# A change to a kernel

A Trainium2 kernel in raw Bass. Each change is traced through the code before it is run; then its result is given, and at the end why.

## The inputs

From the reference program:

~~~python
D_MODEL = 1024
BATCH = 1
SEQ = 512
DEPTH = 2
N_MIXERS = 2
MIX_WIDTH = D_MODEL
X_WIDTH = D_MODEL // 4
N_X_HEADS = 4
X_HEAD_DIM = X_WIDTH // N_X_HEADS
SEQ_MIX_WIDTH = MIX_WIDTH - X_WIDTH
LIN_HEAD_DIM = 128
N_LIN_HEADS = SEQ_MIX_WIDTH // LIN_HEAD_DIM
CONV_WIDTH = 4
CHUNK = 64
SB_HEAD_DIM = 64
N_SB_HEADS = SEQ_MIX_WIDTH // SB_HEAD_DIM
SB_BLOCK = 128
N_MEM = 256
D_FF = 4 * D_MODEL
EPS = 1e-6
N_A_LAYERS = (DEPTH + 1) // 2
N_B_LAYERS = DEPTH // 2
IN_A = 4 * SEQ_MIX_WIDTH + 2 * N_LIN_HEADS + X_WIDTH
IN_B = 3 * SEQ_MIX_WIDTH + X_WIDTH
DEPTH_2 = 1
HG_HEADS = 8
HG_DK = 128
HG_DV = D_MODEL // HG_HEADS
HG_KW = HG_HEADS * HG_DK
HG_VW = HG_HEADS * HG_DV
HG_CHUNK = 32
CONV_WIDTH_2 = D_MODEL
CONV_K = 31
IN_SIZES = (HG_KW, HG_KW, HG_VW, HG_VW, CONV_WIDTH_2, CONV_WIDTH_2, D_MODEL, D_MODEL)
IN_SPLITS = tuple(int(s) for s in np.cumsum(IN_SIZES)[:-1])
N_IN = sum(IN_SIZES)
PEER_HEADS = 8
PEER_NKEYS = 128
PEER_EXPERTS = PEER_NKEYS * PEER_NKEYS
def setup_inputs(seed=0):
    out = dict(first_inputs(seed))
    for name, value in second_inputs(seed + 1).items():
        if name != "x":
            out[name + "_2"] = value
    return out
def setup_inputs(seed=0):
    import zlib
    import numpy as np
    out = dict(_drawn_inputs(seed))
    spreads = {}
    factors = {'mem_norm': 3.521,
     'dt_bias_a': 8.0,
     'ada_b_2': 7.698,
     'norm1_g_2': 8.0,
     'lb_logits_2': 3.765,
     'hg_norm_g_2': 8.0,
     'conv_b_2': 64.0,
     'conv_ln_g_2': 64.0,
     'conv_ln_b_2': 64.0,
     'norm2_g_2': 40.023,
     'final_g_2': 7.812}
    for name, (base, spread) in spreads.items():
        noise = np.random.default_rng([zlib.crc32(name.encode()), seed]).standard_normal(out[name].shape)
        drawn = base * np.exp(spread * noise) if base else spread * noise
        out[name] = jnp.asarray(drawn.astype(out[name].dtype))
    for name, factor in factors.items():
        out[name] = (out[name] * factor).astype(out[name].dtype)
    return out
~~~

## The kernel

This version passes the check below. Parts that the changes do not touch are left out, as marked.

~~~python
from contextlib import ExitStack
import concourse.bass as bass
from concourse import mybir
F32 = mybir.dt.float32
F32R = mybir.dt.float32r
U32 = mybir.dt.uint32
ALU = mybir.AluOpType
ACT = mybir.ActivationFunctionType
AX_X = mybir.AxisListType.X
P = 128
SEQ = 512
D = 1024
DT = D // P
TT = SEQ // P
DEPTH = 2
XW = D // 4
XT = XW // P
XH = 4
XD = XW // XH
# ... lines 20 to 25 stand in the diff
NMEM = 256
FF = 4 * D
FT = FF // P
# ... lines 29 to 38 left out
UNIT_N = 256
# ... lines 40 to 63 left out
        self.sem, self.n, self.bank, self.use = sem, n, bank, use
# ... lines 65 to 67 left out
        self.slot, self.load, self.before = slot, load, before
        self.then, self.split, self.own, self.high, self.space = None, None, None, None, None
def build(nc, a, out):
    ctx = ExitStack()
    with ctx:
        def sb(name, shape, dt=F32):
            return ctx.enter_context(nc.sbuf_tensor(name, shape, dt))
        def sem(name):
            return ctx.enter_context(nc.semaphore(name))
# ... lines 77 to 80 left out
        H = sb("normed", [P, DT, SEQ])
        with nc.sbuf_tensor("split_branch", [P, DT, SEQ], F32R) as split_Y:
            pass
        Y = sb("branch", [P, DT, SEQ])
        ARENA = 24960
        with nc.sbuf_tensor("split_arena", [P, ARENA], F32R) as split_arena:
            pass
        arena = sb("arena", [P, ARENA])
        ident = sb("ident", [P, P])
        ones = sb("ones", [P, P])
        neg_ones = sb("neg_ones", [P, P])
        neg_tri = sb("neg_tri", [P, P])
        causal = sb("causal", [P, P])
# ... lines 94 to 100 left out
        c_col = sb("silu_c", [P, DT])
        lb = sb("lower_bound", [P, 2, DT])
        eps = sb("eps", [P, 1])
        tok = sb("token_scalars", [P, 6, TT * LH])
        memk = sb("mem_keys", [P, DEPTH, XT, NMEM])
# ... lines 106 to 112 stand in the diff
        at = 0
        for name, n in VROWS:
            voff[name] = at
# ... lines 116 to 119 left out
        def region(off, tiles, width=SEQ):
            return arena[:, off:off + tiles * width].rearrange("p (t n) -> p t n", n=width)
        landed = [sem(f"weights_landed{i}") for i in range(RING)]
        half_done = sem("half_unit_done")
        row_done = sem("row_summed")
        psum_full = sem("psum_full")
        bank_out = [sem(f"bank_read{i}") for i in range(8)]
# ... lines 127 to 130 left out
        act_chain = sem("act_step")
        dve_chain = sem("dve_step")
# ... lines 133 to 136 left out
        def aux(bank):
            count["aux"] += 1
            uses[bank] += 1
            return Tile(psum_full, count["aux"], bank, uses[bank])
        slot_units = [[] for _ in range(RING)]
        def unit(src, cols=UNIT_N, slot=None):
            slot = len(units) % RING if slot is None else slot
            held = slot_units[slot]
            u = Unit(len(units), src, cols, slot, len(held) + 1, held[-1] if held else None)
            held.append(u)
            units.append(u)
            return u
        def half_tile(u, half, bank):
            uses[bank] += 1
            return Tile(half_done, 2 * u.u + half + 1, bank, uses[bank])
# ... lines 152 to 155 left out
        ada_units, ada_tiles = [], []
# ... lines 157 to 176 left out
        def plan_memory(l, ada):
# ... lines 178 to 184 left out
            key_tiles.append([half_tile(uk, h, h) for h in range(2)])
            value_tiles.append([half_tile(uv, h, 2 + h) for h in range(2)])
# ... lines 187 to 198 stand in the diff
                u.split = split_halves[0]
                split_halves[0] += 2
# ... lines 201 to 239 left out
        for i in range(4 * LH):
            if i == 2 * LH:
                plan_memory(1, True)
            if i % 2 == 0:
# ... lines 244 to 253 stand in the diff
                elif what in ("turn0", "turn1"):
                    cross[0]["turn"][x].append(aux(7 if what == "turn0" else 4))
                elif what == "out":
# ... lines 257 to 476 left out
        gate_f = region(3 * LH * SEQ, LH)
        intra_f = region(4 * LH * SEQ, LH)
# ... lines 479 to 486 stand in the diff
        state = Y[:, 0:2, :].rearrange("p a (h e) -> p (a h) e", e=P)
        conv_pad = Y[:, :, :].rearrange("p a n -> p (a n)")[:, 0:4 * (SEQ + CONV_A - 1)].rearrange(
            "p (i n) -> p i n", i=4)
        prob_of = [x.rearrange("p a (b m) -> p (a b) m", m=NMEM) for x in (gate_f[:, 0:2, :], region(6 * LH * SEQ - 2 * SEQ, 2))]
        prob_t_of = [gate_f[:, 2:4, :], region(A_SMALL, 2)]
# ... lines 492 to 499 stand in the diff
        kdec_tok = tok[:, 3, :].rearrange("p (h n) -> p h n", n=TT)
        chunk_decay = tok[:, 4, :].rearrange("p (h n) -> p h n", n=TT)
        soft = sb("softmax_rows", [P, 4, TT])
        def split_region(off, tiles, width=SEQ):
            return split_arena[:, off:off + tiles * width].rearrange("p (t n) -> p t n", n=width)
# ... lines 505 to 539 left out
        mem_n = region(2 * LH * SEQ, DT, NMEM)
# ... lines 541 to 607 left out
        conv_ready = sem("conv_ready")
        silu_ready = sem("silu_ready")
        tap_copied = sem("conv_tile_copied")
# ... lines 611 to 617 stand in the diff
        hs_ready = sem("head_square_ready")
        hr_ready = sem("head_rstd_ready")
        hn_out = sem("head_norm_ready")
# ... lines 621 to 683 left out
        gates_act = sem("gate_logs_ready")
        tok_exp = sem("token_decay_ready")
        def full(eng, t):
            eng.wait_ge(t.sem, t.n)
        def have(eng, t):
            eng.wait_ge(bank_out[t.bank], t.use)
# ... lines 690 to 693 left out
        def free(pe, t):
            if t.use > 1:
                pe.wait_ge(bank_out[t.bank], t.use - 1)
        class Chain:
# ... lines 698 to 703 left out
            def link(self, ins):
                self.eng.wait_ge(self.s, self.mark(ins))
            def wait(self, n):
                self.eng.wait_ge(self.s, n)
        def bc_mid(ap, n):
            return ap.unsqueeze(1).to_broadcast([ap.shape[0], n, ap.shape[1]])
# ... lines 710 to 715 left out
        def blk(ap, n):
            return ap[:, n * P:(n + 1) * P]
# ... lines 718 to 794 left out
        def _(pool):
# ... lines 796 to 883 left out
            pool.wait_ge(half_done, 2 * (wide_units[-1].u + 1))
# ... lines 885 to 914 left out
            for r in range(NROW):
# ... lines 916 to 921 left out
                elif slot_of[r] >= 8:
                    pool.wait_ge(half_done, 2 * (rest_units[PH - 3].u + 1))
                elif slot_of[r] >= 6:
                    pool.wait_ge(half_done, 2 * (first_units[slot_of[r] - 4].u + 1))
# ... lines 926 to 929 left out
        def _(pe):
            nrm = [0]
            def norm_sum(t, width=SEQ, sq=None):
                i = nrm[0]
                nrm[0] += 1
                free(pe, t)
                for k in range(DT):
                    pe.wait_ge(sq_ready, DT * i + k + 1)
                    m = pe.matmul(psum[t.bank][:, 0:width], ones[:], sqb[:, k % 2, 0:width] if sq is None else sq[:, k, :],
                                  start=k == 0, stop=k == DT - 1)
                    if k == DT - 1:
                        m.then_inc(psum_full, 1)
# ... lines 942 to 957 stand in the diff
            def project(us, tiles, rhs, width=SEQ, ready=None):
                for j, u in enumerate(us):
                    pe.wait_ge(landed[u.slot], 16 * u.load)
                    for h in range(2):
                        product(u, h, tiles[2 * j + h], rhs, width, ready if j == 0 and h == 0 else None)
                    modulation(u.then)
            def product(u, h, t, rhs, width=SEQ, ready=None):
# ... lines 965 to 969 left out
                m.then_inc(half_done, 1)
            def modulation(u):
# ... lines 972 to 978 left out
                for h in range(2):
                    pe.matmul(psum[t.bank][:, c + h:c + h + 1], mod_part[u.layer][:, u.ada % 2, h * P:(h + 1) * P], ones[:, 0:1],
                              start=True, stop=True).then_inc(half_done, 1)
            pre = [0]
            def normed(k):
                pe.wait_ge(norm_out, DT * pre[0] + k + 1)
            def turn(t, parts):
                free(pe, t)
                at = 0
                for src in parts:
                    r, c = src.shape
                    m = pe.transpose(psum[t.bank][0:c, at:at + r], src, ident[0:r, 0:r])
                    at += r
                m.then_inc(psum_full, 1)
            def cross_scores(l, x):
                r = slice((x % 2) * XD, (x % 2) * XD + XD)
                for b in range(2):
# ... lines 996 to 1001 left out
                    m.then_inc(psum_full, 1)
# ... lines 1003 to 1005 left out
            def cross_value(l, x):
# ... lines 1007 to 1013 left out
                m.then_inc(psum_full, 1)
# ... lines 1015 to 1033 left out
            def split_product(u, h, w, t, a_hi, a_lo, ready=None, order=range(DT)):
# ... lines 1035 to 1038 left out
                m.then_inc(half_done, 1)
            def split_first(us, w, tiles, a_hi, a_lo, ready, order=range(DT), part=slice(0, DT)):
                for i, k in list(enumerate(order))[part]:
                    ready(i)
                    for j, t in enumerate(tiles):
# ... lines 1044 to 1049 left out
                        if i == DT - 1:
                            m.then_inc(half_done, 1)
# ... lines 1052 to 1061 left out
            def mlp(l):
# ... lines 1063 to 1066 left out
                def quarter(i, first):
# ... lines 1068 to 1075 left out
                    for k in range(DT):
                        pe.wait_ge(up_ready, i * QT + (FT * l + k + 1))
                        for h, t in enumerate(m["down_tiles"][0:2]):
# ... lines 1079 to 1081 left out
                            if k == DT - 1:
                                x.then_inc(half_done, 1)
# ... lines 1084 to 1089 left out
                    quarter(i, 0)
                total_sum(m["post"], H, 2)
            normed_x = [H[:, k, :] for k in range(DT)]
# ... lines 1093 to 1102 stand in the diff
                        m = pe.matmul(psum[t.bank][:, 0:XW], mem_n[:, k, n * P:(n + 1) * P], block_of(uv, k, 0, XW),
                                      start=k == 0, stop=k == DT - 1)
# ... lines 1105 to 1136 stand in the diff
                    free(pe, t)
                    pe.wait_ge(hs_ready, i + 1)
                    pe.matmul(psum[t.bank][:], ones[:], l2_sq[i % L2_GROUP], start=True, stop=True).then_inc(psum_full, 1)
            for t in memq_tiles[0]:
# ... lines 1141 to 1143 left out
            for i, t in enumerate(qkv_tiles):
                u = qkv_units[i // 2]
                if i == 2 * LH:
                    memory_keys(1)
                    memory_values(1)
                pe.wait_ge(split_ready, u.split + i % 2 + 1)
                free(pe, t)
                split_product(u, i % 2, column_w, t, high_in[0], each(split_H),
# ... lines 1152 to 1176 stand in the diff
                    for t, rhs in ((kk, k_f), (qk, q_f)):
                        free(pe, t)
                        for n in range(TT):
                            m = pe.matmul(blk(psum[t.bank], n), blk(k_f[:, h, :], n), blk(rhs[:, h, :], n), start=True,
# ... lines 1181 to 1187 stand in the diff
                        t = d["X"][lv][j]
                        free(pe, t)
                        pe.wait_ge(lvl_ready, (g * LEVELS + lv) * GH + j + 1)
                        for n in range(TT):
                            m = pe.matmul(blk(psum[t.bank], n), blk(B_t[j], n), blk(T_t[j], n) if lv else ident[:],
                                          start=True, stop=True)
                        m.then_inc(psum_full, 1)
                    if not lv:
                        continue
                    for j in range(GH):
# ... lines 1198 to 1202 left out
                        if lv < LEVELS - 1:
# ... lines 1204 to 1206 left out
                            m.then_inc(psum_full, 1)
                        for n in range(TT):
                            m = pe.matmul(blk(psum[t.bank], n), blk(X_t[j], n), blk(U_t[j], n), start=True, stop=True)
                        m.then_inc(psum_full, 1)
# ... lines 1211 to 1213 left out
                for j, h in enumerate(heads):
# ... lines 1215 to 1220 left out
                    m.then_inc(psum_full, 1)
# ... lines 1222 to 1226 left out
                    m.then_inc(psum_full, 1)
# ... lines 1228 to 1230 left out
            for n, st in enumerate(scan):
                for g in range(2):
                    if n:
# ... lines 1234 to 1239 left out
                        m.then_inc(psum_full, 1)
# ... lines 1241 to 1501 left out
            def first_half(j, h):
# ... lines 1503 to 1511 left out
                m.then_inc(half_done, 1)
            def first_head():
# ... lines 1514 to 1517 left out
                for k in range(DT):
                    normed(k)
                    for h, t in enumerate(first_tiles[0]):
                        m = pe.matmul(blk(psum[t.bank], 0), block_of(u, k, h * P), H[:, k, 0:P], start=k == 0, stop=k == DT - 1)
                        if k == DT - 1:
                            m.then_inc(half_done, 1)
# ... lines 1524 to 1537 left out
            for i in range(NGRP):
# ... lines 1539 to 1547 left out
                if i == gain_at:
                    for x, t in enumerate(gain_turns):
# ... lines 1550 to 1554 left out
                        m.then_inc(psum_full, 1)
                if i in x_turn_at:
                    n = x_turn_at[i]
                    for x, t in enumerate(x_turns[n]):
                        turn(t, [blk(X[:, 4 * x + j, :], n) for j in range(4)])
        @block.scalar
# ... lines 1561 to 1568 stand in the diff
            def norm_scale(t, src, ready, width=SEQ, sq=None):
                for k in range(DT):
                    ready(act, k)
                    if k >= 2 and sq is None:
# ... lines 1573 to 1578 left out
            def norm_factor(t, width=SEQ, scale=1.0 / D, i=0):
                full(act, t)
                act.activation(rstd[:, i, 0:width], psum[t.bank][:, 0:width], ACT.Ln, bias=eps[:, 0:1],
                               scale=scale).then_inc(bank_out[t.bank], 1)
                have(act, t)
                act.activation(rstd[:, i, 0:width], rstd[:, i, 0:width], ACT.Exp, scale=-0.5).then_inc(rstd_ready, 1)
            def head_scale(tiles, base, src, scale, ready=None, tail=None):
                def finish(i):
# ... lines 1587 to 1590 left out
                    act.activation(rstd[:, i % 2, :], psum[t.bank][:], ACT.Ln, bias=eps[:, 0:1],
                                   scale=scale).then_inc(bank_out[t.bank], 1)
                    have(act, t)
                    act.activation(rstd[:, i % 2, :], rstd[:, i % 2, :], ACT.Exp, scale=-0.5).then_inc(hr_ready, 1)
# ... lines 1595 to 1606 left out
            def take(t, dst, func=ACT.Copy, width=SEQ, rows=slice(0, P)):
                full(act, t)
                act.activation(dst, psum[t.bank][rows, 0:width], func).then_inc(bank_out[t.bank], 1)
            def cross_exp(l, x):
                for b in range(2):
                    t = cross[l]["sc"][x][b]
                    act.wait_ge(neg_max, 2 * (XH * l + x) + b + 1)
                    for n in range(2):
                        m = act.activation(prob_of[l][:, 2 * b + n, :], psum[t.bank][:, n * NMEM:(n + 1) * NMEM], ACT.Exp,
                                           bias=soft[:, 0, 2 * b + n:2 * b + n + 1], scale=XD ** -0.5,
                                           accum_out=soft[:, 1, 2 * b + n:2 * b + n + 1])
# ... lines 1618 to 1623 stand in the diff
            def high_half(u, h, w):
                hi, _ = [x.rearrange("p (k n) -> p k n", n=P) for x in w(u.split + h)]
                act.wait_ge(landed[u.slot], 16 * u.load)
                act.activation(hi, raw(u)[:, :, h * P:(h + 1) * P], ACT.Copy).then_inc(high_ready, 1)
# ... lines 1628 to 1637 left out
            def out_high(l, k):
                act.activation(high_in[l][k], mixed_in[k], ACT.Copy).then_inc(in_high, 1)
# ... lines 1640 to 1644 left out
            def mlp(l):
                m = mlps[l]
                for k in range(DT):
                    residual(act, k)
                    act.activation(in_hi[:, k, :], X[:, k, :], ACT.Identity, scale=vcol("norm_pre_mlp", DT * l + k)).then_inc(
                        in_high, 1)
                    act.activation(Y[:, k, :], X[:, k, :], ACT.Square).then_inc(sq_ready, 1)
                norm_factor(m["norm"])
                with act.Fori(0, QUARTERS) as i:
                    for j, t in enumerate(m["up_tiles"]):
# ... lines 1655 to 1657 left out
                        act.activation(hid_hi[:, j, :], sqb[:, j % 2, :], ACT.Copy).then_inc(hid_high, 1)
# ... lines 1659 to 1668 left out
            for k in range(DT):
                act.activation(mem_n[:, k, :], mem_f[:, k, :], ACT.Square).then_inc(sq_ready, 1)
            norm_factor(norms[1], NMEM, i=1)
            for k in range(DT):
                act.wait_ge(s_x[k // 4], 16)
                act.activation(H[:, k, :], X[:, k, :], ACT.Square).then_inc(sq_ready, 1)
# ... lines 1675 to 1687 left out
            for k in range(DT):
                act.wait_ge(norm_out, DT + k + 1)
                act.activation(high_in[0][k], H[:, k, :], ACT.Copy).then_inc(in_high, 1)
# ... lines 1691 to 1710 stand in the diff
                act.activation(qkv[i], psum[t.bank][:], ACT.Silu).then_inc(bank_out[t.bank], 1)
            def l2_squares(x):
# ... lines 1713 to 1717 left out
            def l2_factors(x):
                log_exp_table()
                for i in range(L2_GROUP * x, L2_GROUP * (x + 1)):
# ... lines 1721 to 1724 left out
                    act.activation(l2_rstd[i % L2_GROUP], psum[t.bank][:], ACT.Ln, bias=eps[:, 0:1]).then_inc(
                        bank_out[t.bank], 1)
                for i in range(L2_GROUP * x, L2_GROUP * (x + 1)):
                    have(act, l2_sums[i])
                    act.activation(l2_rstd[i % L2_GROUP], l2_rstd[i % L2_GROUP], ACT.Exp, scale=-0.5).then_inc(hr_ready, 1)
            for i, t in enumerate(qkv_tiles):
                if i == 2 * LH:
                    silu(i - 1)
                    take_keys(1)
                    column_high(i)
# ... lines 1735 to 1743 stand in the diff
                    if i >= 4:
                        act.wait_ge(conv_ready, i - 3)
                    act.activation(pad, psum[t.bank][:], ACT.Copy).then_inc(tap_copied, 1)
# ... lines 1747 to 1755 stand in the diff
                    silu(i - 1)
                if i + 3 < 4 * LH and not 2 * LH <= i + 3 < 2 * LH + 3:
# ... lines 1758 to 1766 left out
            for g, d in enumerate(delta):
                for j in range(GH):
                    gb = d["prep"][j][0]
                    full(act, gb)
                    act.activation(T_t[j], psum[gb.bank][:], ACT.Exp).then_inc(eg_ready, 1)
                    have(act, gb)
                    act.activation(kdec_tok[:, g * GH + j, :], kdec_tok[:, g * GH + j, :], ACT.Exp)
                    act.activation(U_t[j], U_t[j], ACT.Exp).then_inc(dexp_ready, 1)
# ... lines 1775 to 1782 left out
            for n, st in enumerate(scan):
                for g in range(2):
                    t = st["o"][g]
                    full(act, t)
                    act.activation(q_f[:, g * GH:(g + 1) * GH, n * P:(n + 1) * P], psum[t.bank][:, 0:GH * P].rearrange(
                        "p (h c) -> p h c", c=P), ACT.Copy).then_inc(bank_out[t.bank], 1)
# ... lines 1789 to 1802 left out
            for k in range(DT):
                residual(act, k)
                act.activation(split_Y[:, k, :], X[:, k, :], ACT.Identity, scale=vcol("norm_pre_mix", DT + k)).then_inc(
                    in_high, 1)
                act.activation(H[:, k, :], X[:, k, :], ACT.Square).then_inc(sq_ready, 1)
            norm_factor(norms[2])
            for k in range(DT):
                act.activation(H[:, k, :], X[:, k, :], ACT.Identity, scale=vcol("norm_pre_mix", DT + k)).then_inc(norm_out, 1)
            act.wait_ge(lb_exp, 1)
            act.activation(lb[:], lb[:], ACT.Exp).then_inc(lb_exp, 1)
            full(act, factor_turn)
            act.activation(rstd_tok[:], psum[factor_turn.bank][:, 0:TT], ACT.Copy).then_inc(bank_out[factor_turn.bank], 1)
# ... lines 1815 to 1818 left out
            for i, t in enumerate(sv_tiles):
                full(act, t)
                j, h = divmod(i, 2)
                for n in range(2):
                    m = act.activation(sv_tok[:, 2 * h + n, j * UNIT_N:(j + 1) * UNIT_N],
                                       psum[t.bank][:, n * UNIT_N:(n + 1) * UNIT_N], ACT.Identity,
                                       scale=rstd_tok[:, 2 * h + n:2 * h + n + 1])
# ... lines 1826 to 1895 left out
            for k, t in enumerate(zq_tiles):
                take(t, hq_f[:, k, :])
                if k == 2:
                    for x in range(DT):
                        act.wait_ge(scaled, x + 1)
                        act.activation(Y[:, x, :], Y[:, x, :], ACT.Silu, scale=vcol("conv_ln_g_2", x),
                                       bias=vcol("conv_ln_b_2", x)).then_inc(ln_out, 1)
# ... lines 1903 to 1910 left out
            def head_rms(h):
# ... lines 1912 to 1915 left out
                act.activation(head_rstd[h % 2], psum[t.bank][:], ACT.Ln, bias=eps[:, 0:1],
                               scale=1.0 / P).then_inc(bank_out[t.bank], 1)
# ... lines 1918 to 1967 left out
            def block_factor(t, cols):
                full(act, t)
                act.activation(last_rstd[:, cols], psum[t.bank][:, cols], ACT.Ln, bias=eps[:, 0:1],
                               scale=1.0 / D).then_inc(bank_out[t.bank], 1)
# ... lines 1972 to 2057 left out
        def _(dve):
# ... lines 2059 to 2061 left out
            def take(t, dst, width=SEQ, rows=slice(0, P)):
                full(dve, t)
                dve.tensor_copy(dst, psum[t.bank][rows, 0:width]).then_inc(bank_out[t.bank], 1)
# ... lines 2065 to 2071 left out
            def add_square(sq, k, last=DT - 2):
                if k == 0:
                    return
                dve.wait_ge(sq_ready, sq_seen[0] + k + 1)
                m = dve.tensor_tensor(sq[:, 0, :], sq[:, 0, :], sq[:, k, :], ALU.add)
                if k < last:
                    ch.link(m)
                else:
                    m.then_inc(sq_total, 1)
            def squares_done(n=1):
                sq_seen[0] += DT * n
# ... lines 2083 to 2097 left out
            def sum_modulation(u):
                if u.layer:
                    dve.wait_ge(landed[u.slot], 16 * u.load)
                    dve.tensor_tensor(raw(u), raw(u), bc_last(c_col[:], UNIT_N), ALU.mult).then_inc(mod_scaled, 1)
                dve.wait_ge(mod_scaled, u.ada + 1)
                if u.ada >= 2:
                    dve.wait_ge(half_done, 2 * (ada_units[u.ada - 2].u + 1))
                dve.tensor_reduce(mod_part[u.layer][:, u.ada % 2, :], raw(u).rearrange("p k n -> p n k"), AX_X,
                                  ALU.add).then_inc(mod_sum, 1)
# ... lines 2107 to 2112 left out
            def add_branch_split(post, pre, hi, lo, base, sq=Y):
# ... lines 2114 to 2116 left out
                for k in range(DT + 1):
# ... lines 2118 to 2124 left out
                    if k < DT:
                        ch.wait(marks[k])
                        dve.tensor_tensor(X[:, k, :], X[:, k, :], Y[:, k, :], ALU.add).then_inc(x_ready, 1)
# ... lines 2128 to 2130 left out
            def mlp(l):
# ... lines 2132 to 2134 left out
                def quarter(i, first, last):
# ... lines 2136 to 2147 left out
                    for k, t in enumerate(m["down_tiles"]):
                        dve.wait_ge(t.sem, i * 16 + t.n)
                        if first:
                            dve.tensor_copy(Y[:, k, :], psum[t.bank][:]).then_inc(bank_out[t.bank], 1)
                        else:
                            dve.tensor_tensor(Y[:, k, :], Y[:, k, :], psum[t.bank][:], ALU.add).then_inc(bank_out[t.bank], 1)
# ... lines 2154 to 2168 left out
            def cross_prob(l, x):
# ... lines 2170 to 2172 left out
                dve.tensor_tensor(prob_of[l], prob_of[l], bc_last(soft[:, 3, :], NMEM), ALU.mult).then_inc(prob_ready, 1)
# ... lines 2174 to 2176 left out
            def cross_step(l, what, x):
# ... lines 2178 to 2180 left out
                elif what == "turn1":
                    take(cross[l]["turn"][x][1], prob_t_of[l][:, 1, :])
                elif what == "out":
                    cross_take(l, x)
# ... lines 2185 to 2221 stand in the diff
                dve.wait_ge(tap_ready, i + 1)
                for j in range(CONV_A - 1):
                    m = dve.scalar_tensor_tensor(acc, conv_pad[:, i % 4, j:j + SEQ], vcol("conv_w_a", j * 3 * LH + i), acc,
                                                 ALU.mult, ALU.add)
                    if j < CONV_A - 2:
                        ch.link(m)
                    else:
                        m.then_inc(conv_ready, 1)
            def l2_scale(x):
                for i in range(L2_GROUP * x, L2_GROUP * (x + 1)):
# ... lines 2232 to 2246 stand in the diff
                    cross_step(0, what, x)
                    if what == "l2":
                        l2_scale(x)
            keep_modulation(0)
            for g, d in enumerate(delta):
                heads = range(g * GH, (g + 1) * GH)
                for j, h in enumerate(heads):
                    gb, kk, qk, bb = d["prep"][j]
# ... lines 2255 to 2261 left out
                    dve.tensor_tensor(kdec_tok[:, h, :], psum[gb.bank][:, P - 1::P], gc_tok[:, :, h],
                                      ALU.subtract).then_inc(bank_out[gb.bank], 1)
# ... lines 2264 to 2273 left out
                    dve.tensor_tensor(L_t[j], L_t[j], psum[bb.bank][:], ALU.mult).then_inc(bank_out[bb.bank], 1)
# ... lines 2275 to 2345 left out
            layer_ada = [u for u in ada_units if u.layer == 1]
            done_ada = 0
# ... lines 2348 to 2725 left out
def kernel(**inputs):
# ... lines 2727 to 2729 left out
    def partitions(w):
        return w.reshape(-1, P, w.shape[1]).transpose(1, 0, 2)
    def units_of(w):
        return np.concatenate([x.reshape(-1, UNIT_K, P, x.shape[1] // UNIT_N, UNIT_N).transpose(0, 3, 2, 1, 4).reshape(
            -1, P, UNIT_K * UNIT_N) for x in w])
    wa = inputs["w_in_a"][0]
    tables = {"peer_uv": np.concatenate([inputs["peer_u_2"][0], inputs["peer_v_2"][0]], axis=1),
# ... lines 2737 to 2743 stand in the diff
        tables[name] = units_of(inputs[name])
    nc = bacc.Bacc("TRN2", target_bir_lowering=False, num_devices=1)
# ... lines 2746 to 2753 left out
~~~

## The check

Each version is built for the chip and then run in the instruction-level simulator with its race detector on. The run must end, and the outputs must be finite and agree with the reference within bounds. A version can fail by a data race, a semaphore race, a deadlock, NaN or inf, wrong values, a read of memory that it has not written, or a refusal by the build. The simulator fills memory that was never written with NaN and refuses most reads of bytes that still belong to an earlier tile.

## Change 1, to the kernel above

~~~diff
--- before.py
+++ after.py
@@ -20,6 +20,7 @@
 MW = D - XW
 MT = MW // P
 LH = MW // P
+HC = 32 + LH
 SH = MW // 64
 SD = 64
 CONV_A = 4
@@ -106,7 +107,7 @@
         memv = sb("mem_values", [P, DEPTH, 2, XW])
         sqb = sb("squares", [P, 2, SEQ])
         rstd = sb("rstd", [P, 2, SEQ])
-        small6 = sb("head_scalars", [LH, 2])
+        small6 = sb("head_scalars", [P, 2])
         rstd_tok = sb("rstd_tokens", [P, TT])
         psum = [ctx.enter_context(nc.psum_tensor(f"bank{i}", [P, 512], F32)) for i in range(8)]
         voff = {}
@@ -187,12 +188,11 @@
         mem_sum = aux(4)
         plan_memory(0, False)
         norms = [aux(5), mem_sum]
+        head_unit = unit(a["w_head_a"], HC)
+        head_tile = half_tile(head_unit, 1, 6)
         uses_q = unit(a["w_mem_q_a"])
         memq_units = [[uses_q]]
         memq_tiles = [[half_tile(uses_q, h, h) for h in range(2)]]
-        head_unit = unit(a["w_head_a"], 2 * LH)
-        head_tile = half_tile(head_unit, 1, 6)
-        head_turn = aux(7)
         split_halves, own_halves, high_halves = [0], [0], [0]
         def split_units(us, high=False):
             for u in us:
@@ -244,10 +244,8 @@
                 qkv_units.append(unit(a["w_in_a"][i // 2]))
                 follow(qkv_units[-1])
             qkv_tiles.append(half_tile(qkv_units[-1], i % 2, i % 4))
-            if i == 0:
-                decay_sum, beta_turn = aux(7), aux(6)
-            elif i == 1:
-                decay_turn = aux(7)
+            if i == 1:
+                head_turn = aux(7)
             for what, x in beside(i):
                 if what == "scores":
                     cross[0]["sc"][x] += [aux(4), aux(6)]
@@ -479,8 +477,10 @@
         kdec_f = region(5 * LH * SEQ, LH)
         memq_f = region(6 * LH * SEQ, XT)
         A_SMALL = (6 * LH + XT) * SEQ
-        beta6 = arena[0:LH, A_SMALL:A_SMALL + SEQ]
-        gc6 = arena[0:LH, A_SMALL + SEQ:A_SMALL + 2 * SEQ]
+        head_rows = arena[:, A_SMALL:A_SMALL + SEQ]
+        beta6, gc6 = head_rows[0:LH], head_rows[HC - LH:HC]
+        soft6, decay6 = arena[HC - LH:HC, A_SMALL + SEQ:A_SMALL + 2 * SEQ], Y[HC - LH:HC, 6, :]
+        dt6, rate6 = [small6[HC - LH:HC, i:i + 1] for i in range(2)]
         spare = region(A_SMALL + 2 * SEQ, 8)
         pool512 = [Y[:, i, :] for i in range(8)] + [spare[:, i, :] for i in range(8)]
         L_t, B_t, T_t, U_t, X_t = [[pool512[5 * j + i] for j in range(GH)] for i in range(5)]
@@ -492,8 +492,6 @@
         l2_sq = [sqb[:, 0, :], sqb[:, 1, :], Y[:, 6, :]]
         l2_rstd = [rstd[:, 0, :], rstd[:, 1, :], Y[:, 7, :]]
         qkv = [region(0, 3 * LH)[:, i, :] for i in range(3 * LH)]
-        decay_in, decay_abs = tok[:, 5, :], tok[:, 3, :]
-        dt_row, decay_row = tok[:, 4, 0:LH], tok[:, 4, LH:2 * LH]
         beta_tok = tok[:, 0, :].rearrange("p (n h) -> p n h", h=LH)
         gc_tok = tok[:, 1, :].rearrange("p (n h) -> p n h", h=LH)
         bg_tok = tok[:, 2, :].rearrange("p (n h) -> p n h", h=LH)
@@ -611,7 +609,6 @@
         tap_ready = sem("conv_first_tap_ready")
         beta_ready = sem("beta_ready")
         rows_ready = sem("head_rows_ready")
-        head_in = sem("decay_input_ready")
         factors_ready = sem("l2_factor_ready")
         s_small = sem("head_scalars_landed")
         gates_ready = sem("gates_ready")
@@ -942,16 +939,16 @@
                     elif sq is None:
                         m.then_inc(sq_used, 1)
             sums = [0]
-            def total_sum(t, sq, alone=1):
+            def total_sum(t, sq, alone=1, width=SEQ):
                 i = nrm[0]
                 nrm[0] += 1
                 sums[0] += 1
                 free(pe, t)
                 pe.wait_ge(sq_total, sums[0])
-                pe.matmul(psum[t.bank][:], ones[:], sq[:, 0, :], start=True, stop=False)
+                pe.matmul(psum[t.bank][:, 0:width], ones[:], sq[:, 0, :], start=True, stop=False)
                 for k in range(DT - alone, DT):
                     pe.wait_ge(sq_ready, DT * i + k + 1)
-                    m = pe.matmul(psum[t.bank][:], ones[:], sq[:, k, :], start=False, stop=k == DT - 1)
+                    m = pe.matmul(psum[t.bank][:, 0:width], ones[:], sq[:, k, :], start=False, stop=k == DT - 1)
                 m.then_inc(psum_full, 1)
             def block_of(u, k, c, n=P):
                 return (ring[:, u.slot, :] if u.space is None else u.space)[:, k * u.cols + c:k * u.cols + c + n]
@@ -1093,10 +1090,12 @@
             normed_mem = [mem_n[:, k, :] for k in range(DT)]
             def memory_keys(l, ready=None):
                 project([kv_units[l][0]], key_tiles[l], normed_mem, NMEM, ready)
-            def memory_values(l):
+            def memory_values(l, between=None):
                 uv = kv_units[l][1]
                 pe.wait_ge(landed[uv.slot], 16 * uv.load)
                 for n in range(2):
+                    if n and between:
+                        between()
                     t = value_tiles[l][n]
                     free(pe, t)
                     for k in range(DT):
@@ -1105,32 +1104,18 @@
                     m.then_inc(half_done, 1)
                 modulation(uv.then)
             pe.wait_ge(s_const, 1)
-            norm_sum(norms[1], NMEM, mem_n)
+            total_sum(norms[1], mem_n, width=NMEM)
             memory_keys(0, normed)
             pre[0] += 1
-            memory_values(0)
-            total_sum(norms[0], H)
-            project(memq_units[0], memq_tiles[0], normed_x, ready=normed)
-            pre[0] += 1
+            memory_values(0, lambda: total_sum(norms[0], H))
             pe.wait_ge(landed[head_unit.slot], 16 * head_unit.load)
             free(pe, head_tile)
-            for n in range(TT):
-                for k in range(DT):
-                    m = pe.matmul(psum[head_tile.bank][:, n * 2 * LH:(n + 1) * 2 * LH], blk(H[:, k, :], n),
-                                  block_of(head_unit, k, 0, 2 * LH), start=k == 0, stop=k == DT - 1)
-                if n % 2:
-                    m.then_inc(half_done, 1)
-            free(pe, head_turn)
-            pe.wait_ge(s_small, 32)
-            for i in range(2):
-                m = pe.matmul(psum[head_turn.bank][:, i * LH:(i + 1) * LH], small6[:, i:i + 1].to_broadcast([LH, P]),
-                              ident[0:LH, 0:LH], start=True, stop=True)
-            m.then_inc(psum_full, 1)
-            def decay_rows():
-                pe.wait_ge(gates_ready, 1)
-                free(pe, decay_sum)
-                pe.matmul(psum[decay_sum.bank][:, 0:TT * LH], causal[:], decay_in, start=True, stop=True).then_inc(psum_full, 1)
-                turn(beta_turn, [beta_tok[:, n, :] for n in range(TT)])
+            for k in range(DT):
+                normed(k)
+                m = pe.matmul(psum[head_tile.bank][0:HC, :], block_of(head_unit, k, 0, HC), H[:, k, :], start=k == 0, stop=k == DT - 1)
+            m.then_inc(half_done, 2)
+            pre[0] += 1
+            project(memq_units[0], memq_tiles[0], normed_x)
             def l2_group(x):
                 for i in range(L2_GROUP * x, L2_GROUP * (x + 1)):
                     t = l2_sums[i]
@@ -1152,25 +1137,23 @@
                               (lambda k: pe.wait_ge(in_split, k + 1)) if i == 0 else None)
                 if i % 2:
                     modulation(u.then)
-                if i == 0:
-                    decay_rows()
-                elif i == 1:
-                    have(pe, decay_sum)
-                    turn(decay_turn, [gc_tok[:, n, :] for n in range(TT)])
+                if i == 1:
+                    pe.wait_ge(beta_ready, 1)
+                    pe.wait_ge(gates_ready, 1)
+                    turn(head_turn, [blk(head_rows[0:HC], n) for n in range(TT)])
                 for what, x in beside(i):
                     cross_step(0, what, x)
                     if what == "l2":
                         l2_group(x)
             for t in qkv_tiles:
                 have(pe, t)
-            have(pe, beta_turn)
-            have(pe, decay_turn)
+            have(pe, head_turn)
             for g, d in enumerate(delta):
                 heads = range(g * GH, (g + 1) * GH)
                 for j, h in enumerate(heads):
                     gb, kk, qk, bb = d["prep"][j]
                     free(pe, gb)
-                    pe.matmul(psum[gb.bank][:], ident[0:LH, h:h + 1].to_broadcast([LH, P]), gc6, start=True,
+                    pe.matmul(psum[gb.bank][:], ident[:, HC - LH + h:HC - LH + h + 1].to_broadcast([P, P]), head_rows, start=True,
                               stop=True).then_inc(psum_full, 1)
                     if j == 0 and g == 0:
                         pe.wait_ge(hn_out, 2 * LH)
@@ -1181,7 +1164,7 @@
                                           stop=True)
                         m.then_inc(psum_full, 1)
                     free(pe, bb)
-                    pe.matmul(psum[bb.bank][:], ident[0:LH, h:h + 1].to_broadcast([LH, P]), beta6, start=True,
+                    pe.matmul(psum[bb.bank][:], ident[:, h:h + 1].to_broadcast([P, P]), head_rows, start=True,
                               stop=True).then_inc(psum_full, 1)
                 for lv in range(LEVELS):
                     for j in range(GH):
@@ -1561,8 +1544,8 @@
         def _(act):
             ch = Chain(act, act_chain)
             act.dma_start(vec[:, 0:VN], a["vectors"]).then_inc(s_vec, 16)
-            act.dma_start(small6[:, 0:1], a["dt_bias_a"].rearrange("o h -> h o")).then_inc(s_small, 16)
-            act.dma_start(small6[:, 1:2], a["a_log_a"].rearrange("o h -> h o")).then_inc(s_small, 16)
+            act.dma_start(dt6, a["dt_bias_a"].rearrange("o h -> h o")).then_inc(s_small, 16)
+            act.dma_start(rate6, a["a_log_a"].rearrange("o h -> h o")).then_inc(s_small, 16)
             nrm = [0]
             def log_exp_table():
                 act.preload_act_table_set("natural_log_exp_and_others")
@@ -1618,6 +1601,9 @@
                     m.then_inc(bank_out[t.bank], 1)
             def cross_step(l, what, x):
                 if what == "scores":
+                    if l == 0 and x == 1:
+                        have(act, head_turn)
+                        act.activation(tok[:, 2, :], tok[:, 1, :], ACT.Exp).then_inc(tok_exp, 1)
                     cross_exp(l, x)
                 elif what == "turn0":
                     take(cross[l]["turn"][x][0], prob_t_of[l][:, 0, :])
@@ -1691,20 +1677,19 @@
             take_values(0)
             column_high(0)
             column_high(1)
+            full(act, head_tile)
+            raw6 = psum[head_tile.bank]
+            act.wait_ge(rows_ready, 1)
+            act.activation(beta6, raw6[0:LH, :], ACT.Sigmoid).then_inc(beta_ready, 1)
+            act.wait_ge(s_small, 32)
+            log_exp_table()
+            ch.link(act.activation(soft6, raw6[HC - LH:HC, :], ACT.Abs, bias=dt6))
+            ch.link(act.activation(soft6, soft6, ACT.Exp, scale=-1.0))
+            act.activation(soft6, soft6, ACT.Ln, bias=1.0).then_inc(gates_act, 1)
+            act.activation(rate6, rate6, ACT.Exp).then_inc(gates_act, 1)
             for t, dst in zip(memq_tiles[0], (memq_f[:, 0, :], memq_f[:, 1, :])):
                 take(t, dst)
             column_high(2)
-            full(act, head_tile)
-            head_out = psum[head_tile.bank][:, 0:TT * 2 * LH].rearrange("p (n h) -> p n h", h=2 * LH)
-            act.activation(beta_tok, head_out[:, :, 0:LH], ACT.Sigmoid).then_inc(beta_ready, 1)
-            full(act, head_turn)
-            log_exp_table()
-            act.activation(dt_row, psum[head_turn.bank][:, 0:LH], ACT.Copy).then_inc(rows_ready, 1)
-            act.activation(decay_row, psum[head_turn.bank][:, LH:2 * LH], ACT.Exp).then_inc(bank_out[head_turn.bank], 1)
-            act.wait_ge(head_in, 1)
-            ch.link(act.activation(decay_abs, decay_in, ACT.Abs))
-            ch.link(act.activation(decay_abs, decay_abs, ACT.Exp, scale=-1.0))
-            act.activation(decay_abs, decay_abs, ACT.Ln, bias=1.0).then_inc(gates_act, 1)
             def silu(i):
                 t = qkv_tiles[i]
                 act.wait_ge(conv_ready, i + 1)
@@ -1735,9 +1720,6 @@
                     column_high(i + 1)
                     take_values(1)
                     column_high(i + 2)
-                if i == 1:
-                    have(act, decay_sum)
-                    act.activation(tok[:, 2, :], tok[:, 1, :], ACT.Exp).then_inc(tok_exp, 1)
                 if i < 3 * LH:
                     pad = conv_pad[:, i % 4, CONV_A - 1:]
                     full(act, t)
@@ -1747,9 +1729,6 @@
                     act.wait_ge(tap_copied, i + 1)
                     act.activation(psum[t.bank][:], psum[t.bank][:], ACT.Copy,
                                    scale=vcol("conv_w_a", (CONV_A - 1) * 3 * LH + i)).then_inc(tap_ready, 1)
-                    if i == 0:
-                        full(act, beta_turn)
-                        act.activation(beta6, psum[beta_turn.bank][0:LH, :], ACT.Copy).then_inc(bank_out[beta_turn.bank], 1)
                 else:
                     take(t, gate_f[:, i - 3 * LH, :], ACT.Silu)
                 if 1 <= i <= 3 * LH and i != 2 * LH:
@@ -2185,37 +2164,44 @@
             dve.wait_ge(s_const, 1)
             dve.wait_ge(s_vec, 16)
             dve.memset(conv_pad[:, :, 0:CONV_A - 1], 0.0)
+            dve.memset(head_rows, 0.0).then_inc(rows_ready, 1)
+            for k in range(1, DT - 1):
+                add_square(mem_n, k)
+            squares_done()
             normalize(mem_f, mem_n, lambda k: vcol("mem_norm", k), NMEM, 1)
-            squares_done()
             for k in range(1, DT - 1):
                 add_square(H, k)
             squares_done()
             normalize(X, H, lambda k: vcol("norm_pre_mix", k))
-            head_out = psum[head_tile.bank][:, 0:TT * 2 * LH].rearrange("p (n h) -> p n h", h=2 * LH)
-            by_head = decay_in.rearrange("p (n h) -> p n h", h=LH)
+            full(dve, head_tile)
+            dve.wait_ge(s_small, 32)
+            dve.wait_ge(beta_ready, 1)
+            dve.wait_ge(gates_act, 1)
+            dve.tensor_scalar(decay6, psum[head_tile.bank][HC - LH:HC, :], dt6, 0.0, ALU.add, ALU.max).then_inc(
+                bank_out[head_tile.bank], 1)
+            have(dve, head_tile)
+            ch.link(dve.tensor_tensor(decay6, decay6, soft6, ALU.add))
+            dve.wait_ge(gates_act, 2)
+            ch.link(dve.tensor_scalar(decay6, decay6, rate6, -1.0, ALU.mult, ALU.mult))
             dve.wait_ge(rows_ready, 1)
-            dve.wait_ge(beta_ready, 1)
-            m = dve.tensor_tensor(by_head, head_out[:, :, LH:], bc_mid(dt_row, TT), ALU.add)
-            m.then_inc(head_in, 1)
-            dve.wait_ge(head_in, 1)
-            dve.sem_inc(bank_out[head_tile.bank], 1)
-            have(dve, head_turn)
-            dve.wait_ge(gates_act, 1)
-            ch.link(dve.scalar_tensor_tensor(decay_in, decay_in, 0.0, decay_abs, ALU.max, ALU.add))
-            dve.scalar_tensor_tensor(by_head, by_head, -1.0, bc_mid(decay_row, TT), ALU.mult, ALU.mult).then_inc(gates_ready, 1)
-            full(dve, head_tile)
+            for n in range(TT):
+                m = dve.tensor_tensor_scan(blk(gc6, n), ones[HC - LH:HC, :], blk(decay6, n), 0.0, ALU.mult, ALU.add)
+            m.then_inc(gates_ready, 1)
+            layer_ada = [u for u in ada_units if u.layer == 0]
+            sum_modulation(layer_ada[0])
+            full(dve, memq_tiles[0][1])
             for k in range(DT):
                 dve.wait_ge(in_high, k + 1)
                 dve.tensor_tensor(split_H[:, k, :], H[:, k, :], f32(high_in[0][k]), ALU.subtract).then_inc(in_split, 1)
-            def decay_sums():
-                take(decay_sum, tok[:, 1, :], width=TT * LH)
-            def decay_factors():
-                full(dve, decay_turn)
-                dve.tensor_copy(gc6, psum[decay_turn.bank][0:LH, :]).then_inc(bank_out[decay_turn.bank], 1)
+            def token_heads():
+                full(dve, head_turn)
+                turned = psum[head_turn.bank][:, 0:TT * HC].rearrange("p (n c) -> p n c", c=HC)
+                dve.tensor_copy(beta_tok, turned[:, :, 0:LH])
+                dve.tensor_copy(gc_tok, turned[:, :, HC - LH:HC]).then_inc(bank_out[head_turn.bank], 1)
+            def token_decay():
                 dve.wait_ge(tok_exp, 1)
                 dve.tensor_tensor(tok[:, 2, :], tok[:, 2, :], tok[:, 0, :], ALU.mult)
             dve.wait_ge(s_const, 2)
-            layer_ada = [u for u in ada_units if u.layer == 0]
             def convolve_in(i):
                 t = qkv_tiles[i]
                 acc = psum[t.bank][:]
@@ -2232,15 +2218,15 @@
                     dve.wait_ge(hr_ready, i + 1)
                     dve.scalar_tensor_tensor(qkv[i], qkv[i], P ** -0.5 if i < LH else 1.0, l2_rstd[i % L2_GROUP], ALU.mult,
                                              ALU.mult).then_inc(hn_out, 1)
-            done_ada = 0
+            done_ada = 1
             for i in range(4 * LH):
                 while done_ada < len(layer_ada) and layer_ada[done_ada].u < qkv_units[i // 2].u + 2:
                     sum_modulation(layer_ada[done_ada])
                     done_ada += 1
-                if i == 1:
-                    decay_sums()
-                elif i == 2:
-                    decay_factors()
+                if i == 2:
+                    token_heads()
+                elif i == 5:
+                    token_decay()
                 if i < 3 * LH:
                     convolve_in(i)
                 for what, x in beside(i):
@@ -2737,7 +2723,7 @@
               "x": partitions(inputs["x"][0].T), "mem": partitions(inputs["mem"][0].T),
               "vectors": np.concatenate([inputs[n].reshape(-1, P) for n, _ in VROWS]).T,
               "w_in_a": units_of(wa[None, :, 0:4 * MW]),
-              "w_head_a": partitions(wa[:, 4 * MW:4 * MW + 2 * LH]).reshape(P, -1),
+              "w_head_a": partitions(np.insert(wa[:, 4 * MW:4 * MW + 2 * LH], [LH] * (HC - 2 * LH), 0.0, axis=1)).reshape(P, -1),
               "w_mem_q_a": units_of(wa[None, :, 4 * MW + 2 * LH:])[0],
               "peer_keys_2": inputs["peer_keys_2"].reshape(HP * NKEY, P).T}
     for name in ("w_in_b", "w_mem_kv", "w_out", "w_up", "w_down", "ada_w_2", "w_in_2", "w_a_2", "w_b_2", "w_out_2", "peer_wq_2"):
~~~

### Trace

1. The diff in order, with LH = 768/128 = 6.
 - Constants and planning: HC = 38. `small6` becomes [P, 2]. The head unit moves ahead of `uses_q` with 38 columns (tile on bank 6). `head_turn` becomes `aux(7)` at i == 1, and `decay_sum`, `beta_turn` and `decay_turn` disappear.
 - Buffers: `head_rows` is arena columns 19456..19968 on all partitions, with beta in rows 0..5 and gc in rows 32..37. `soft6` is rows 32..37 of the next 512 columns, `decay6` is Y tile 6, and `dt6`/`rate6` are rows 32..37 of `small6`.
 - PE: `total_sum` gains a width and serves the memory norm. The second value tile is preceded by the X norm's sum. The head product is feature-major and increments `half_done` by 2. There is one turn at i == 1, and row broadcasts now contract over 128 rows.
 - ACT: the two small DMAs are retargeted. Sigmoid, softplus and rate come before the memq takes. The `tok` exponential moves into scores x == 1.
 - DVE: memset of `head_rows`, adds for `mem_n`, gates and a scan, an early `sum_modulation`, a new wait on memq, `token_heads` at i == 2 and `token_decay` at i == 5.
 - Host: `np.insert` pads the head weights.

2. Does the host layout match? `[LH] * (HC - 2 * LH)` is 26 copies of index 6. Beta therefore stays in columns 0..5, zeros fill 6..31 and decay takes 32..37. `partitions` then gives [128, 8, 38], reshaped to 304 columns. `block_of(head_unit, k, 0, HC)` reads k*38..k*38+38, which matches. The output is 38 partitions by 512 fp32, one bank.

3. Do the counts agree after the reorder? The unit plan is uk, uv, head, memq, and PE order is keys, values, head, memq. `m.then_inc(half_done, 2)` takes the counter from 2u to 2u+2, the value `half_tile(head_unit, 1, 6)` holds. The Trainium skill's overview gives compute increments as 1. A printed refusal of 2 does not exist, and no wait needs the skipped 2u+1. This remains a small build uncertainty. For `psum_full`, `mem_sum` is planned before `norms[0]`, and the sums run in that order. At i == 1 both the plan and PE place `head_turn` before `beside(1)`.

4. Memory norm. DVE runs k = 1, middle 3, last 6: `add_square(mem_n, k)` waits `sq_ready` 2, 4, 7, and k = 6 raises `sq_total` to 1. PE multiplies `sq[:, 0, :]`, then waits `sq_ready` 8 for k = 7. The H norm takes `sums` = 2, i = 1, ending at `sq_ready` 16. Could `normalize(mem_f, mem_n, ...)` overwrite squares still being read? It needs the rstd that ACT forms from the finished PE sum. The full text of `normalize` is left out, but its rstd input imposes that chain.

5. Can `between` deadlock PE? PE waits `sq_total` 2 before value tile 1. ACT squares H straight after the memory factor, and its `take_values(0)` stands after the `high_in` copies, which need `norm_out`. Thus ACT does not need value tile 1 until the X sum has been consumed. No cycle there.

6. H is read by head (`normed(k)`, pre = 1, `norm_out` 9..16) and afterwards by memq. DVE's `split_H` writes may share H's bytes; that declaration is left out. Removing the late `full(dve, head_tile)` would expose memq's reads, but `full(dve, memq_tiles[0][1])` waits for the last PE product that uses normal H. The in-high copies are covered by `in_high`.

7. Gates. ACT waits `rows_ready` 1 before writing beta rows, so the memset precedes them. It waits `s_small` 32 before using `dt6`. Abs and Exp are linked, then Ln raises `gates_act` to 1 and rate's Exp raises it to 2. Both are on ACT, whose queue the skill states is strict FIFO, so the count names one order.
 Do ACT and DVE meet on bank 6? DVE waits `beta_ready` and `gates_act` 1, after both ACT reads. Its one PSUM read increments `bank_out`, and `have` closes the in-place dependency.
 The formula is max(x+dt, 0) + ln(1+exp(-|x+dt|)), times exp(a_log), times -1: the old one.

8. Operand placement: PSUM, `dt6`, `soft6`, `rate6`, `ones[32:38]`, `decay6` and `gc6` all begin at partition 32. Two-input VectorE operations thus start in one quadrant, which clears the hazard the skill describes for differing quadrants. The scan computes ones*state + decay from 0.0 in blocks 0..127, 128..255, ..., 384..511. This equals the inclusive causal sums, assuming the usual scan operand order. The multiply is linked before it. `rows_ready` orders the memset with gc.

9. Are the 128-row contractions clean? The memset covers all rows, beta and gc replace 12, and the rest are zero. `ident[:, 32 + h]` selects gc row h; `ident[:, h]` selects beta. No NaN is multiplied by zero. Does another buffer own these columns early? The printed alias `region(A_SMALL, 2)` belongs to layer 1's transposed probabilities. The place of `mem_f` is left out. `spare` starts at 20480, beyond. `decay6` precedes l2's use of Y tile 6, and conv_pad ends 12 floats into tile 4.

10. The turn: four [38, 128] sources give offsets 0, 38, 76, 114, ending at 152. PE waits `beta_ready` and `gates_ready`. DVE at i == 2 copies columns 0..5 and 32..37 of each block, and the second copy frees bank 7. The old `decay_turn` also used bank 7 and was freed at i == 2, so its release time in `beside` is unchanged. PE's i == 1 product and modulation need nothing from DVE's i == 2.

11. The moved exponential: ACT's `have(act, head_turn)` follows both copies, then `tok_exp` lets DVE multiply at i == 5. Is there a cycle? If scores 1 stands at `beside(5)` or earlier, ACT there needs at most `silu(4)`, whose `conv_ready` 5 DVE has already given. A later slot would block, as `silu(5)` needs `convolve_in(5)`. The body of `beside` is left out, so its slot cannot be read.

12. Early `sum_modulation(layer_ada[0])` waits `mod_scaled` 1. Its unit's load needs earlier slots consumed, which PE does without the postponed `in_split`. `done_ada = 1` avoids a second sum. The scaler's code is left out, but no printed line makes it depend on DVE's split.

13. Weighing: layout, counts, quadrants and waits agree, and the H overwrite carries a replacement wait. The riskiest new access is the 128-row read of `head_rows`, closed by `dve.memset(head_rows, 0.0).then_inc(rows_ready, 1)`. The residual risk is a hang at `tok_exp` through the unseen schedule, or an early alias of the arena. A pass is the forecast.

Verdict before the run: it passes the check (chance of passing: 75 in 100).

### Result

The version passed the check. It also gave the right result on a Trainium2 chip.

## Why change 1 passed

A near version failed with a data race:

~~~text
PsumBankConflict: PSUM bank conflict (core 0): Activation READ(bank6) and the earlier DVE READ(bank6) both use PSUM bank 6, partitions 32-63, and nothing orders them: the earlier instruction is DVE instruction #31 and engine Activation is only synchronized with DVE instructions through #30.
[cut]
~~~

From that version to this one:

~~~diff
--- before.py
+++ after.py
@@ -2176,8 +2176,9 @@
             full(dve, head_tile)
             dve.wait_ge(s_small, 32)
-            ch.link(dve.tensor_scalar(decay6, psum[head_tile.bank][HC - LH:HC, :], dt6, 0.0, ALU.add, ALU.max))
             dve.wait_ge(beta_ready, 1)
             dve.wait_ge(gates_act, 1)
-            dve.sem_inc(bank_out[head_tile.bank], 1)
+            dve.tensor_scalar(decay6, psum[head_tile.bank][HC - LH:HC, :], dt6, 0.0, ALU.add, ALU.max).then_inc(
+                bank_out[head_tile.bank], 1)
+            have(dve, head_tile)
             ch.link(dve.tensor_tensor(decay6, decay6, soft6, ALU.add))
             dve.wait_ge(gates_act, 2)
~~~

ACT and DVE both read the head product in bank 6, and both touch its decay rows 32..37. ACT's sigmoid reads `raw6[0:LH, :]` and its Abs reads `raw6[HC - LH:HC, :]`; DVE's `tensor_scalar` reads `psum[head_tile.bank][HC - LH:HC, :]`. `full(dve, head_tile)` only shows that PE has finished, so it does not separate the two readers.

In this version `dve.wait_ge(beta_ready, 1)` and `dve.wait_ge(gates_act, 1)` stand before that `tensor_scalar`. `gates_act` reaches 1 at the Ln, which follows the linked Abs, so ACT's read of rows 32..37 is over by then.

The near version placed the same `tensor_scalar` before both waits. The message names two reads of bank 6, partitions 32-63, with nothing ordering them; the ACT one is likely the Abs, since the sigmoid stays in partitions 0..5.

The rule comes from the message, and the Trainium skill's PSUM page agrees: two engines on one bank and 32-partition quadrant at the same time collide on trn2, ScalarE read against VectorE read included. No chip run of the near version is shown. The release of the bank now rides on the read itself, and `have(dve, head_tile)` orders the next in-place step.

The trace in hindsight. Step 7 decided it: it asked whether ACT and DVE meet on bank 6 and closed that with `beta_ready` and `gates_act` 1, the waits that the near version's read preceded. Step 13 nevertheless called the 128-row read of `head_rows` the riskiest access, while the near run shows trouble at bank 6.

The pass settles for the check step 3's doubt about `then_inc(half_done, 2)`, step 8's scan operand order, step 11's slot for scores 1 and step 13's early alias of the arena; the correct chip run is reported separately. Step 4 rested on part of `normalize`, step 6 on the unseen `split_H` declaration, step 9 on the unseen place of `mem_f`, steps 10 and 11 on the unseen `beside`, and step 12 on the unseen scaler.

To carry over. When a change lets ScalarE and VectorE both read one matmul result, check that a semaphore orders the two reads in each shared bank and 32-partition quadrant; a wait on the matmul alone does not.
